# A change to a kernel

A Trainium2 kernel in raw Bass. Each change is traced through the code before it is run; then its result is given, and at the end why.

## The inputs

From the reference program:

~~~python
D_MODEL = 1024
BATCH = 1
SEQ = 256
DEPTH = 1
DEC_BATCH = 1
DEC_SEQ = 512
PAST_LEN = 128
DIFF_HEADS = 4
DIFF_HEAD_DIM = 64
DIFF_WIDTH = DIFF_HEADS * 2 * DIFF_HEAD_DIM
NA_HEADS = 8
NA_HEAD_DIM = 64
NA_WIDTH = NA_HEADS * NA_HEAD_DIM
GRID_W = 64
NA_WIN_ROWS = 8
NA_WIN_COLS = 16
NA_QCB = NA_WIN_COLS
NA_KCB = 2 * NA_WIN_COLS
NA_NCB = GRID_W // NA_QCB
GATE_WIDTH = 2 * D_MODEL
IN_SPLITS = [DIFF_WIDTH, 2 * DIFF_WIDTH, 3 * DIFF_WIDTH, 3 * DIFF_WIDTH + NA_WIDTH, 3 * DIFF_WIDTH + 2 * NA_WIDTH, 3 * DIFF_WIDTH + 3 * NA_WIDTH]
IN_WIDTH = 3 * DIFF_WIDTH + 3 * NA_WIDTH + GATE_WIDTH
T5_BUCKETS = 32
T5_MAX_DIST = 128
Q_BLOCK = 128
N_EXPERTS = 16
EXPERT_FF = 2816
CAPACITY_FACTOR = 2
EPS = 1e-6
kernel_name = "hybrid_diffattn_natten_ec_encoder"
_drawn_inputs = setup_inputs
def setup_inputs(seed: int = 0) -> dict:
    key = jax.random.key(seed)
    ks = jax.random.split(key, 24)
    f32 = jnp.float32
    def nrm(k, shape, scale):
        return scale * jax.random.normal(k, shape, f32)
    def gain(k, shape):
        return 1.0 + 0.02 * jax.random.normal(k, shape, f32)
    return {
        "x_prompt": nrm(ks[0], (BATCH, SEQ, D_MODEL), 1.0),
        "x_sample": nrm(ks[1], (DEC_BATCH, DEC_SEQ, D_MODEL), 1.0),
        "norm1_g": gain(ks[2], (DEPTH, D_MODEL)),
        "w_in": nrm(ks[3], (DEPTH, D_MODEL, IN_WIDTH), D_MODEL ** -0.5),
        "diff_q_norm": gain(ks[4], (DEPTH, DIFF_HEAD_DIM)),
        "diff_k_norm": gain(ks[5], (DEPTH, DIFF_HEAD_DIM)),
        "lambda_q1": nrm(ks[6], (DEPTH, DIFF_HEAD_DIM), 0.1),
        "lambda_k1": nrm(ks[7], (DEPTH, DIFF_HEAD_DIM), 0.1),
        "lambda_q2": nrm(ks[8], (DEPTH, DIFF_HEAD_DIM), 0.1),
        "lambda_k2": nrm(ks[9], (DEPTH, DIFF_HEAD_DIM), 0.1),
        "diff_subln_g": gain(ks[10], (DEPTH, 2 * DIFF_HEAD_DIM)),
        "rel_bias": nrm(ks[11], (T5_BUCKETS, DIFF_HEADS), 0.2),
        "na_q_norm": gain(ks[12], (DEPTH, NA_HEAD_DIM)),
        "na_k_norm": gain(ks[13], (DEPTH, NA_HEAD_DIM)),
        "na_rpb": nrm(ks[14], (DEPTH, NA_HEADS, 2 * NA_WIN_ROWS - 1, 2 * NA_WIN_COLS - 1), 0.2),
        "w_branch_diff": nrm(ks[15], (DEPTH, DIFF_WIDTH, D_MODEL), DIFF_WIDTH ** -0.5),
        "w_branch_na": nrm(ks[16], (DEPTH, NA_WIDTH, D_MODEL), NA_WIDTH ** -0.5),
        "w_out": nrm(ks[17], (DEPTH, D_MODEL, D_MODEL), D_MODEL ** -0.5),
        "norm2_g": gain(ks[18], (DEPTH, D_MODEL)),
        "w_router": nrm(ks[19], (DEPTH, D_MODEL, N_EXPERTS), D_MODEL ** -0.5),
        "w_expert_gate": nrm(ks[20], (DEPTH, N_EXPERTS, D_MODEL, EXPERT_FF), D_MODEL ** -0.5),
        "w_expert_up": nrm(ks[21], (DEPTH, N_EXPERTS, D_MODEL, EXPERT_FF), D_MODEL ** -0.5),
        "w_expert_down": nrm(ks[22], (DEPTH, N_EXPERTS, EXPERT_FF, D_MODEL), EXPERT_FF ** -0.5),
    }
def setup_inputs(seed=0):
    import zlib
    import numpy as np
    out = dict(_drawn_inputs(seed))
    spreads = {}
    factors = {'norm1_g': 2.838,
     'diff_q_norm': 4.521,
     'diff_k_norm': 3.909,
     'lambda_q1': 3.732,
     'lambda_k2': 8.0,
     'diff_subln_g': 4.205,
     'na_q_norm': 8.0,
     'na_k_norm': 8.0,
     'na_rpb': 2.69,
     'norm2_g': 3.677}
    for name, (base, spread) in spreads.items():
        noise = np.random.default_rng([zlib.crc32(name.encode()), seed]).standard_normal(out[name].shape)
        drawn = base * np.exp(spread * noise) if base else spread * noise
        out[name] = __import__('jax').numpy.asarray(drawn.astype(out[name].dtype))
    for name, factor in factors.items():
        out[name] = (out[name] * factor).astype(out[name].dtype)
    return out
~~~

## The kernel

This version passes the check below. Parts that the changes do not touch are left out, as marked.

~~~python
import math
from contextlib import ExitStack
import concourse.bass as bass
from concourse import mybir
P = 128
D = 1024
SP_, SS = 256, 512
N = SP_ + SS
NT = N // P
KD = D // P
HW = 512
FF = 2816
E = 16
# ... lines 14 to 16 left out
CP, CS = 2 * SP_ // E, 2 * SS // E
CAP = CP + CS
# ... lines 19 to 33 left out
C_ID, C_TOK, C_SLOT, C_POW = 0, 128, 134, 198
# ... lines 35 to 43 left out
        _at = CHUNKS[-1][2] + CHUNKS[-1][3] if CHUNKS else 0
        CHUNKS.append((_stage, _kind, _at, 1 if _kind[:2] == "br" else 2))
UNITS = CHUNKS[-1][2] + CHUNKS[-1][3]
OUT_ORDER = [(0, 0), (1, 0), (0, 1), (1, 1)] + [(_t, _c) for _t in range(2, NT) for _c in range(2)]
# ... lines 48 to 53 stand in the diff
for _kind, _q in (("gate", 0), ("up", 0), ("gate", 1), ("up", 1), ("down", 0), ("gate", 2), ("up", 2), ("down", 1), ("down", 2)):
    XU += [(_kind, _q, _c) for _c in range(len((DT if _kind == "down" else KT)[_q]))]
NXU = len(XU)
# ... lines 57 to 70 left out
def encoder(nc, x_prompt, x_sample, x_turned, w_in, vectors, lambdas, bias_diff, bias_prompt, bias_sample, w_branch_diff, w_branch_na,
            w_out, norm2_g, w_expert_gate, w_expert_up, w_expert_down, consts, y_prompt, y_sample):
    ctx = ExitStack()
    with ctx:
        BASE = -(-nc.sbuf_base // 64) * 64
        def at(name, off, cols, parts=P, dt=F32):
            return nc.alloc_sbuf_tensor_at(name, [parts, cols], dt, offset=BASE + 4 * off)[:, :]
# ... lines 78 to 83 left out
        idxf = at("idxf", 856, E + 1, CAP)
        gate_s = at("gate_s", 880, E + 1, CAP)
# ... lines 86 to 88 left out
        xv = at("x", 960, NT * D).rearrange("p (t d) -> p t d", t=NT)
# ... lines 90 to 110 left out
        xT = at("xT", 31680, KD * N).rearrange("p (k n) -> p k n", k=KD)
# ... lines 112 to 120 left out
        tn = at("tn", 19392, 2048).rearrange("p (b n) -> p b n", b=2)
        tT = at("tT", 21440, 2048).rearrange("p (b k n) -> p b k n", b=2, k=KD)
        g2b = at("g2b", 40896, 1024)
        G = at("G", 27072, 4 * E * 64, dt=BF16).rearrange("p (b e s) -> p b e s", b=4, e=E)
        rk = at("rk", 29120, 64).rearrange("p (t e) -> p t e", t=4)
        R = at("R", 29216, 128).rearrange("p (t e c) -> p t e c", t=4, c=2)
# ... lines 127 to 142 stand in the diff
        xTl = at("xT_low", 26304, KD * CAP, dt=F32R)
        hidh = at("hidden_high", 48192, 2 * FT * CAP, dt=F32R).rearrange("p (b n) -> p b n", b=2)
        hidl = at("hidden_low", 49728, 2 * FT * CAP, dt=F32R).rearrange("p (b n) -> p b n", b=2)
        ye = at("y_rows", 30208, D, CAP)
        xraw = at("x_w_raw", 31680, RAWS * XUNIT).rearrange("p (b n) -> p b n", b=RAWS)
        xe = at("gathered", 44736, D, CAP)
        hid = at("hidden", 45760, PF, CAP)
        sg = at("silu", 46784, PF, CAP)
        ident = cst[:, C_ID:C_ID + 128]
        tokid = cst[:, C_TOK:C_TOK + NT]
# ... lines 153 to 155 left out
        rs = small[:, 32:64].rearrange("p (b n) -> p b n", b=4)
        nss = small[:, 64:70]
        nrs = small[:, 72:78]
# ... lines 159 to 168 left out
        rsm = small[:, 136:142]
        rrs = small[:, 144:150]
        m8 = small[0:E, 152:160]
        one = small[0:E, 168:169]
        zero = small[0:E, 169:170]
        aff = small[:, 200:296].rearrange("p (t e) -> p t e", t=NT)
        PS = ctx.enter_context(nc.psum_tensor("PS", [P, 8, 512], F32))
        gate_sums = PS[0:CAP, 0:2, :].rearrange("p b n -> p (b n)")
        up_sums = PS[0:CAP, 2:4, :].rearrange("p b n -> p (b n)")
        t_dram = nc.dram_tensor("t_dram", [N, D], F32, kind="Internal").ap()
        v_dram = nc.dram_tensor("v_dram", [SS, HW], F32, kind="Internal").ap()
        s_x = [sem(f"x_loaded{t}") for t in range(NT)]
# ... lines 181 to 189 left out
        s_dv = sem("dve_chain")
# ... lines 191 to 198 left out
        x_split = sem("x_unit_split_ready")
        x_used = sem("x_unit_used")
        sems = {}
        def S(stage, name):
            k = f"{stage}_{name}"
            if k not in sems:
                sems[k] = sem(k)
            return sems[k]
        chain_count = [0]
        def xsrc(a, b, t):
            return a[t * P:(t + 1) * P, :] if t < 2 else b[(t - 2) * P:(t - 1) * P, :]
# ... lines 210 to 225 left out
        def out_done(eng, t, c):
            eng.wait_ge(w_prod, NT * OUT + 2 * OUT_ORDER.index((t, c)) + 2)
# ... lines 228 to 248 left out
        def _(sp):
# ... lines 250 to 257 left out
            def load_unit(n, src):
                if n == UNITS - 1:
                    stage_done(sp, 5)
                    sp.dma_start(w_last, src.rearrange("p (k c) -> p k c", k=4)).then_inc(S("o", "last_unit_loaded"), 16)
                    return
                if n >= 2:
                    sp.wait_ge(w_split, n - 1)
                sp.dma_start(wraw[:, n % 2], src.rearrange("p (k c) -> p k c", k=4)).then_inc(w_loaded[n % 2], 16)
            sp.dma_start(rows, vectors).then_inc(s_rows, 16)
            first = src_of("pd", "q", 0).rearrange("p (k c) -> p k c", k=4)
            for k in range(4):
                sp.dma_start(xT[:, k, :], x_turned[:, k, :]).then_inc(S("n1", f"xT_loaded{k}"), 16)
                sp.dma_start(wraw[:, 0, k], first[:, k]).then_inc(S("n1", f"w_loaded{k}"), 16)
            for i in range(2, 4):
                sp.dma_start(xT[:, 2 * i:2 * i + 2, :], x_turned[:, 2 * i:2 * i + 2, :]).then_inc(s_xT[i], 16)
            load_unit(1, src_of("pd", "q", 1))
            for t in range(NT):
                sp.dma_start(xv[:, t, :], xsrc(x_prompt, x_sample, t)).then_inc(s_x[t], 16)
            for stage, kind, u0, nu in CHUNKS:
                for u in range(max(u0, 2), u0 + nu):
                    load_unit(u, src_of(stage, kind, u - u0))
                if kind == "gate_d0":
                    grid = v_dram.rearrange("(r c) n -> r c n", c=GW)
                    for half in range(2):
                        for t in range(2 + 2 * half, 4 + 2 * half):
                            sp.wait_ge(S("pn", "pused"), 2 * NT + V_ORDER["pn"].index(t) + 1)
                            sp.dma_start(v_dram[(t - 2) * P:(t - 1) * P, :], vv[:, t, :]
                                         ).then_inc(s_vst[half], 16)
                    for half, j in ((0, 0), (0, 1), (1, 0), (1, 1), (0, 2), (0, 3), (1, 2), (1, 3)):
                        c0 = WINDOWS[j]
                        sp.wait_ge(s_vst[max(half, j // 2)], 32)
                        sp.dma_start(vw[j // 2][:, j % 2, half, :], grid[4 * half:4 * half + 4, c0:c0 + 32, :]
                                     ).then_inc(s_vw[j // 2], 16)
# ... lines 291 to 297 stand in the diff
            with sp.Fori(0, E) as e:
                for w, (kind, q, c) in enumerate(XU):
                    sp.wait_ge(x_split, e * NXU + w + 1)
                    b = w % RAWS
                    sp.dma_start(xraw[:, b, 0:unit_width(w)], unit_source(e, w)).then_inc(x_loaded[b], 16)
        @block.gpsimd
        def _(pool):
# ... lines 305 to 324 left out
            rsqrt(nrs, nss, NT, S("n1", "ss"), 1, S("n1", "rs"))
            def norm_rs(stage, jobs, w):
                for j in range(jobs):
                    rsqrt(rs[:, j % 4, 0:w], ss[:, j % 4, 0:w], w, S(stage, "ss"), j + 1, S(stage, "rs"))
# ... lines 329 to 339 left out
            norm_rs("pn", 12, 8)
            norm_rs("yd", NT, 4)
            for h in range(2, 8):
# ... lines 343 to 358 stand in the diff
                    part = r3[:, :, :, m, :]
                    pool.wait_ge(S("rt", "pool"), chain[0])
                    i = g.tensor_copy(part, r)
                    if m < 2:
                        i.then_inc(S("rt", "pool"), 1)
                        pool.wait_ge(S("rt", "pool"), chain[0] + 1)
                        g.tensor_tensor(r, r, part, ALU.subtract).then_inc(S("rt", "pool"), 1)
# ... lines 366 to 377 stand in the diff
            nc.gpsimd.tensor_tensor(xl[:, 0, 0:n], xraw[:, 0, 0:n], xh[:, 0, 0:n].bitcast(F32), ALU.subtract
                                    ).then_inc(x_split, 1)
            pool.wait_ge(S("n2", "stored0"), 48)
            pool.wait_ge(S("n2", "stored1"), 48)
            pool.wait_ge(S("rt", "tables"), 1)
            def gather(e):
                col = min(e, E - 1) + 1
                pool.indirect_dma_start(xe, None, t_dram, bass.IndirectOffsetOnAxis(ap=idxi[:, col:col + 1], axis=0)
                                        ).then_inc(S("x", "xe"), 16)
            def scatter(e):
                pool.wait_ge(S("x", "ye"), e + 2)
                for y, rows, idx in ((y_sample, ye[0:CS, :], idxs), (y_prompt, ye[CS:CAP, :], idxp)):
# ... lines 390 to 392 left out
                pool.sem_inc(S("x", "ye_free"), 1)
            pool.sem_inc(S("x", "ye_free"), 2)
# ... lines 395 to 397 left out
            pool.dma_start(idxp, idxi[CS:CAP, :]).then_inc(S("x", "idxp"), 16)
# ... lines 399 to 401 left out
            pool.wait_ge(S("x", "residual_stored"), 16 * NT)
# ... lines 403 to 411 left out
        def _(pe):
            mm = nc.tensor.matmul
            pe.sem_inc(x_used, SPLITS)
            def split_product(out, sh, sl, mh, ml, first, last):
                mm(out, sh, mh, start=first, stop=False)
                mm(out, sh, ml, start=False, stop=False)
                return mm(out, sl, mh, start=False, stop=last)
# ... lines 419 to 423 left out
                i.then_inc(S(stage, done), 1)
            def chunk_steps(chunks):
                return [(c, u, t) for c in range(len(chunks)) for u in range(chunks[c][3]) for t in range(NT)]
# ... lines 427 to 433 stand in the diff
                    bank_free(c, t)
                for k in range(4):
                    i = split_product(PS[:, t, :], sh[:, 4 * u + k, tile * P:(tile + 1) * P],
# ... lines 437 to 473 left out
            def attend(br, stage, following):
# ... lines 475 to 477 left out
                L = ATT[br]
                for step in range(len(L) + 5):
                    if step == 2:
                        chunk_product([c for c in CHUNKS if c[0] == stage], 2, 1, NT - 1, hTh, hTl, None)
                    if step < len(L):
                        c, qt, t0, nt = L[step]
# ... lines 484 to 495 left out
                    if 0 <= a < len(L):
                        h, qt, t0, nt = L[a]
# ... lines 498 to 514 left out
                    if 0 <= a < len(L):
                        h, qt, t0, nt = L[a]
                        if a == 0:
                            pe.wait_ge(S(stage, "pused"), 3 * NT)
                        pe.wait_ge(S(br, "probs" if br == "diff" else "exp"), a + 1)
# ... lines 520 to 533 left out
            def g_bank_free(c, t):
                if c > 0:
                    kind = chunks[c - 1][1]
                    pe.wait_ge(S("g", "sig" if kind[:4] == "gate" else "mul"), NT * ((c - 1) // 2) + t + 1)
# ... lines 538 to 571 left out
            def out_product(t, c, u, ks=range(4)):
                n = OUT_ORDER.index((t, c))
                bank = out_bank(t, c)
                if u == 0:
                    pe.wait_ge(*((S("g", "mul"), 3 * NT + bank + 1) if n < 2 else (S("o", "added"), n - 1)))
                if t == 0:
                    pe.wait_ge(w_split, OUT + 2 * c + u + 1)
                if c == 0:
                    pe.wait_ge(S("o", "tev"), u * NT + t + 1)
                uh, ul = split_slot(OUT + 2 * c + u)
                for k in ks:
                    i = split_product(PS[:, bank, :], hTh[:, 4 * u + k, t * P:(t + 1) * P],
                                      hTl[:, 4 * u + k, t * P:(t + 1) * P], uh[:, k], ul[:, k],
                                      u == 0 and k == 0, u == 1 and k == 3)
                if ks[-1] == 3:
                    i.then_inc(w_prod, 1)
            def out(t, c):
                for u in range(2):
                    out_product(t, c, u)
            def transpose_x(t, halves=(0, 1)):
                for q in halves:
                    pe.wait_ge(S("o", "added"), OUT_ORDER.index((t, q)) + 1)
                    if t > 0:
                        pe.wait_ge(S("n2", "tev"), 2 * (t - 1) + q + 1)
                    else:
                        pe.wait_ge(S("g", "mul"), 3 * NT + 4)
                    for k in range(4):
                        i = nc.tensor.transpose(PS[:, 2 + q, k * P:(k + 1) * P],
                                                xv[:, t, (4 * q + k) * P:(4 * q + k + 1) * P], ident)
                    i.then_inc(S("n2", "tr"), 1)
            def router_logits(t, ks=range(KD)):
                if ks[0] == 0:
                    pe.wait_ge(*((S("rt", "exp"), t - 1) if t >= 2 else (S("g", "mul"), 4 * NT)))
                    pe.wait_ge(S("rt", "weights"), 1)
                for k in ks:
                    if k % 4 == 0:
                        pe.wait_ge(*((S("n2", "tev"), 2 * t + k // 4 + 1) if (t, k) != (NT - 1, 4) else
                                     (S("n2", "last_tev"), 1)))
                    i = mm(PS[:, 4 + t % 2, 0:E], tT[:, t % 2, k, :], wrt_v[:, k, :], start=k == 0, stop=k == KD - 1)
                if ks[-1] == KD - 1:
                    i.then_inc(S("rt", "logits"), 1)
            def transpose_aff(t):
                pe.wait_ge(S("rt", "aff"), t + 1)
                pe.wait_ge(*((S("rt", "copied"), t - 1) if t >= 2 else (S("o", "tev"), 2 * NT)))
                nc.tensor.transpose(PS[0:E, 6 + t % 2, 0:P], aff[:, t, :], ident).then_inc(S("rt", "affT"), 1)
            def transpose_rank(bank, cum, nt, val):
                pe.wait_ge(S("rt", "rank"), val)
                for t in range(nt):
                    i = nc.tensor.transpose(PS[:, bank, t * E:(t + 1) * E], cum[:, t * P:(t + 1) * P], ident[0:E, 0:E])
                i.then_inc(S("rt", "rkT"), 1)
# ... lines 622 to 625 left out
            router_logits(0)
            transpose_x(1)
            out(2, 1)
            router_logits(1)
            transpose_aff(0)
# ... lines 631 to 682 stand in the diff
                                            xe[:, (4 * q + k) * P:(4 * q + k + 1) * P], ident[0:CAP, 0:CAP])
                i.then_inc(S("x", "misc"), 1)
            table_products(0)
            table_products(1)
            pe.wait_ge(S("rt", "tables"), 1)
            pe.wait_ge(S("x", "xe"), 16)
            for q in range(PRE):
# ... lines 690 to 695 stand in the diff
            with pe.Fori(0, E) as e:
                for w, (kind, q, c) in enumerate(XU):
                    b = w % SPLITS
                    pe.wait_ge(x_split, e * NXU + w + 1 + RAWS)
                    if kind == "down":
# ... lines 701 to 704 left out
                        for f in range(nf):
                            g = f0 + f
                            for half in range(2):
                                cols = slice(half * 512, (half + 1) * 512)
                                i = split_product(PS[0:CAP, 4 + half, :], hT[0][:, q % 2, g, :], hT[1][:, q % 2, g, :],
# ... lines 710 to 739 left out
        def _(act):
            a_ = nc.scalar.activation
            unit = [0]
            def split_units(upto):
                while unit[0] < min(upto, UNITS):
# ... lines 745 to 753 left out
                    a_(split_slot(n)[0], w_last if n == UNITS - 1 else wraw[:, n % 2], ACT.Copy).then_inc(w_high, 1)
                    unit[0] += 1
            act.wait_ge(s_rows, 16)
            for k in range(KD):
                act.wait_ge(*((S("n1", f"xT_loaded{k}"), 16) if k < 4 else (s_xT[k // 2], 16)))
                a_(hTh[:, k, :], xT[:, k, :], ACT.Copy, scale=g1[:, k:k + 1]).then_inc(S("n1", "high"), 1)
                if k < 4:
                    act.wait_ge(S("n1", f"w_loaded{k}"), 16)
                    a_(wh[:, 0, k], wraw[:, 0, k], ACT.Copy).then_inc(S("n1", "w_high"), 1)
            unit[0] = 1
            split_units(2)
            for t in range(NT):
                act.wait_ge(s_x[t], 16)
                if t > 0:
                    act.wait_ge(S("n1", "sq"), t)
                a_(junk, xv[:, t, :], ACT.Square, accum_out=nss[:, t:t + 1]).then_inc(S("n1", "sq"), 1)
            act.wait_ge(S("n1", "sq"), NT)
            act.wait_ge(S("n1", "high"), KD)
            act.sem_inc(s_pha, 1)
            def square(stage, j, src, scale=1.0):
                if j >= 2:
                    act.wait_ge(S(stage, "ss"), j - 1)
                a_(sq[:, j % 2, :], src, ACT.Square, scale=scale).then_inc(S(stage, "sq"), 1)
            def evac_t(stage, jt, g0):
# ... lines 778 to 781 left out
                if c == 0 and stage == "pn" and t >= 2:
                    for row in range(2):
                        r = 2 * (t - 2) + row
                        into = qT[:, :, SP_:N].rearrange("p c (j r q) -> p c r j q", j=4, r=8)[:, :, r]
                        i = a_(into, src.rearrange("p c (r j q) -> p c r j q", r=2, j=4)[:, :, row], ACT.Copy,
                               scale=gain)
# ... lines 788 to 792 left out
            def project(stage, g0):
                chunks = [c for c in CHUNKS if c[0] == stage]
                jt = 0
                for c, (_, kind, u0, nu) in enumerate(chunks):
# ... lines 797 to 808 left out
                    if stage == "pd" and c == 1:
                        act.wait_ge(s_lam, 1)
                        a_(lam[:, 2:4], lam[:, 0:2], ACT.Exp).then_inc(s_lae, 1)
# ... lines 812 to 818 left out
                act.sem_inc(s_pha, 1)
            def attend(br):
                L = ATT[br]
                maps, turned = (sT, aT) if br == "diff" else (s_na, aT_na)
                for step in range(len(L) + 5):
# ... lines 824 to 826 left out
                    if a < len(L):
# ... lines 828 to 833 left out
                        i.then_inc(S(br, "exp"), 1)
                    a = step - 3
                    if 0 <= a < len(L):
# ... lines 837 to 840 left out
                        a_(turned[:, a % 2, 0:n], PS[:, 4 + a % 2, 0:n], ACT.Copy).then_inc(S(br, "aT"), 1)
                    a = step - 5
                    if br == "diff" and a >= 0:
                        h, qt, t0, nt = L[a]
                        act.wait_ge(S(br, "pv"), a + 1)
                        a_(y_tok[br][:, t0 + qt, h * P:(h + 1) * P], PS[:, 6 + a % 2, 0:P], ACT.Copy,
                           scale=ri[:, a % 8, 0:1]).then_inc(S(br, "out"), 1)
                act.wait_ge(S(br, "aT"), len(L))
                act.sem_inc(s_pha, 1)
            act.wait_ge(S("n1", "rs"), 1)
# ... lines 851 to 855 left out
            def high_t(stage, jt, dst, signal, val, gain=None):
                act.wait_ge(signal, val)
                src = PS[:, 6 + jt % 2, :].rearrange("p (c n) -> p c n", c=4)
                if len(dst.shape) == 4:
                    src = PS[:, 6 + jt % 2, :].rearrange("p (c r q) -> p c r q", c=4, r=8)
                i = a_(dst, src, ACT.Copy) if gain is None else a_(dst, src, ACT.Copy, scale=gain)
# ... lines 862 to 866 left out
            for c, (_, kind, u0, nu) in enumerate(chunks):
                split_units(u0 + nu + 1)
                if kind[:4] == "gate":
                    half = int(kind[6])
                    for t in range(NT):
                        cols = slice(t * P, (t + 1) * P)
                        if kind == "gate_d0":
                            high_t("g", t, yTh[:, :, cols], S("g", "yd_t"), t + 1, gains[:, 2:3])
                        elif kind == "gate_n0":
                            dst = yTh[:, :, cols] if t < 2 else window_order(yTh[:, :, SP_:N])[:, :, t - 2]
                            high_t("g", NT + t, dst, S("g", "yn_t"), t + 1)
                        elif kind == "gate_n1":
                            merged_high(t)
                        product_done(act, chunks[c], t)
# ... lines 881 to 887 stand in the diff
                split_units(u0 + nu + 2)
            act.wait_ge(S("g", "sig"), 4 * NT)
            act.sem_inc(s_pha, 1)
# ... lines 891 to 894 left out
            def square_x(t):
                act.wait_ge(S("o", "added"), max(OUT_ORDER.index((t, c)) for c in range(2)) + 1)
                if t >= 2:
                    act.wait_ge(S("n2", f"stored{t % 2}"), 16 * (t // 2))
                a_(tn[:, t % 2, :], xv[:, t, :], ACT.Square, accum_out=nss2[:, t:t + 1]).then_inc(S("n2", "sq"), 1)
            def turned_x(t, halves=(0, 1)):
                for q in halves:
                    act.wait_ge(S("n2", "tr"), 2 * t + q + 1)
                    if t >= 2:
                        act.wait_ge(S("rt", "logits"), t - 1)
                    a_(tT[:, t % 2, 4 * q:4 * q + 4, :], PS[:, 2 + q, :].rearrange("p (k n) -> p k n", k=4), ACT.Copy
                       ).then_inc(S("n2", "tev"), 1)
            def exp_logits(t):
                act.wait_ge(S("rt", "shift"), t + 1)
                a_(aff[:, t, :], PS[:, 4 + t % 2, 0:E], ACT.Exp, bias=rmx[:, t:t + 1], scale=nrs2[:, t:t + 1],
                   accum_out=rsm[:, t:t + 1]).then_inc(S("rt", "exp"), 1)
            square_x(0)
            square_x(1)
            turned_x(0)
            turned_x(1)
            exp_logits(0)
# ... lines 916 to 926 stand in the diff
            square_x(5)
            exp_logits(5)
            def unit_high(e, w):
# ... lines 930 to 932 left out
                a_(xh[:, w % SPLITS, 0:n], xraw[:, w % RAWS, 0:n], ACT.Copy).then_inc(x_high, 1)
            out_done(act, NT - 1, 1)
            unit_high(0, 0)
            for b in range(2):
                act.wait_ge(S("n2", f"stored{b}"), 48)
            for w in range(1, SPLITS):
                unit_high(0, w)
            def misc_high(what, j, n, bank):
                act.wait_ge(S("x", "misc"), n)
                if what == "tokens":
                    dst, c0, w = xTh, j * 4 * CAP, 4 * CAP
                else:
                    part, f0, nf = hidden_round(j)
                    dst, c0, w = hidh[:, part % 2, :], f0 * CAP, nf * CAP
                a_(dst[:, c0:c0 + w], PS[:, bank, 0:w], ACT.Copy).then_inc(S("x", "misc_high"), 1)
            for q in range(PRE):
                misc_high("tokens", q, q + 1, 6 + q)
            def expert_body(e, last):
                for u in range(NXU):
# ... lines 952 to 960 left out
                    if u == 0:
                        act.wait_ge(x_used, e * NXU + SPLITS)
                        act.wait_ge(S("x", "ye_free"), e + 1)
                        a_(ye.rearrange("p (h d) -> p h d", h=2), PS[0:CAP, 4:6, :], ACT.Copy,
                           scale=gate_s[:, bass.ds(e, 1)]).then_inc(S("x", "ye"), 1)
                    if kind == "gate" and c == len(KT[q]) - 1:
# ... lines 967 to 970 left out
                        a_(sg[:, 0:w], gate_sums[:, 0:w], ACT.Silu).then_inc(S("x", "silu"), 1)
# ... lines 972 to 976 left out
            a_(ye.rearrange("p (h d) -> p h d", h=2), PS[0:CAP, 4:6, :], ACT.Copy,
               scale=gate_s[:, E:E + 1]).then_inc(S("x", "ye"), 1)
        @block.vector
        def _(dve):
            v = nc.vector
            def link(ins):
                chain_count[0] += 1
                ins.then_inc(s_dv, 1)
                dve.wait_ge(s_dv, chain_count[0])
# ... lines 986 to 995 left out
            dve.sem_inc(x_split, RAWS - 1)
            dve.wait_ge(s_rows, 16)
            def mean_eps(out, in_, w, done):
                return v.tensor_scalar(out, in_, 1.0 / w, EPS, ALU.mult, ALU.add).then_inc(done, 1)
# ... lines 1000 to 1007 left out
            dve.sem_inc(w_split, 1)
# ... lines 1009 to 1013 left out
            dve.sem_inc(s_phd, 1)
# ... lines 1015 to 1036 left out
            def scale_q(stage, j, dst, src, heads, hd):
                dve.wait_ge(S(stage, "rs"), j + 1)
# ... lines 1039 to 1042 left out
            def scale_proj(stage, j):
                if j >= 2:
                    dve.wait_ge(S(stage, "tr"), j - 1)
                dve.wait_ge(S(stage, "rs"), j + 1)
                r = rs[:, j % 4, 0:8].unsqueeze(2).to_broadcast((P, 8, 64))
                v.scalar_tensor_tensor(qn[:, j % 2, :].rearrange("p (h d) -> p h d", h=8),
                                       PS[:, j % NT, :].rearrange("p (h d) -> p h d", h=8), nrs[:, j % NT:j % NT + 1],
                                       r, ALU.mult, ALU.mult).then_inc(S(stage, "qn"), 1)
                dve.wait_ge(S(stage, "qn"), j + 1)
                dve.sem_inc(S(stage, "pused"), 1)
# ... lines 1053 to 1065 left out
            def project(stage):
# ... lines 1067 to 1089 left out
                dve.sem_inc(s_phd, 1)
            def attend(br):
                L = ATT[br]
                maps = sT if br == "diff" else s_na
                for step in range(len(L) + 5):
# ... lines 1095 to 1097 left out
                    if a < len(L):
                        h, qt, t0, nt = L[a]
# ... lines 1100 to 1109 left out
                        for m in range(2):
                            table = bias_of(br, h if br == "diff" else 2 * h + m, t0, qt)
                            i = v.tensor_tensor_reduce(
                                out=maps[:, a % 4, m, 0:n], in0=PS[:, 2 * (a % 2) + m, 0:n],
                                in1=table[:, 0:n],
                                scale=-1.0, scalar=3.0e38, op0=ALU.add, op1=ALU.min,
# ... lines 1116 to 1120 left out
                    if br == "na" and 0 <= a < len(L):
                        dve.wait_ge(S(br, "exp"), a + 1)
                        v.reciprocal(ri[:, a % 8, :], sm[:, a % 4, :]).then_inc(S(br, "probs"), 1)
                    a = step - 2
                    if br == "diff" and 0 <= a < len(L):
                        n = L[a][3] * P
                        dve.wait_ge(S(br, "exp"), a + 1)
# ... lines 1128 to 1134 left out
                    if br == "na" and 0 <= a < len(L):
                        h, qt, t0, nt = L[a]
# ... lines 1137 to 1143 left out
                dve.sem_inc(s_phd, 1)
            dve.wait_ge(S("n1", "rs"), 1)
# ... lines 1146 to 1160 left out
            def merged_low(j):
                t, q = j % NT, j // NT
                dst = (slice(None), slice(4 * q, 4 * q + 4), slice(t * P, (t + 1) * P))
                low_t("o", j, hTl[dst], hTh[dst])
            chunks = [c for c in CHUNKS if c[0] == "g"]
            for c, (_, kind, u0, nu) in enumerate(chunks):
# ... lines 1167 to 1177 left out
                if kind[:2] == "br":
                    half = int(kind[4])
                    for t in range(NT):
                        product_done(dve, chunks[c], t)
                        dve.wait_ge(S("g", "sig"), NT * (c // 2) + t + 1)
                        m = mm_[:, t, half * 512:(half + 1) * 512]
                        if kind[3] == "d":
                            v.tensor_tensor(m, m, PS[:, t, :], ALU.mult).then_inc(S("g", "mul"), 1)
# ... lines 1186 to 1193 left out
            dve.sem_inc(s_phd, 1)
# ... lines 1195 to 1197 left out
            v.tensor_tensor(wrt_v, wrt_v, g2.unsqueeze(2).to_broadcast((P, KD, E)), ALU.mult).then_inc(S("rt", "weights"), 1)
            v.memset(one, 1.0)
            v.memset(zero, 0.0)
            dve.wait_ge(S("rt", "g2"), 16)
            def add_x(t, c):
                out_done(dve, t, c)
                if c == 0:
                    dve.wait_ge(s_x[t], 32)
                xs = xv[:, t, c * 512:(c + 1) * 512]
                v.tensor_tensor(xs, xs, PS[:, out_bank(t, c), :], ALU.add).then_inc(S("o", "added"), 1)
            def mean_x(t):
                dve.wait_ge(S("n2", "sq"), t + 1)
                mean_eps(nss2[:, t:t + 1], nss2[:, t:t + 1], D, S("n2", "ss"))
            def norm_x(t):
# ... lines 1212 to 1233 stand in the diff
                return v.tensor_tensor(out, rank.unsqueeze(2).to_broadcast((P, out.shape[1], w)),
                                       slot1[:, 0:w].unsqueeze(1).to_broadcast((P, out.shape[1], w)), ALU.is_equal)
            def table(p0, w, bank, e0, e1):
# ... lines 1237 to 1242 stand in the diff
            mean_x(0)
            norm_x(0)
            add_x(1, 1)
# ... lines 1246 to 1248 left out
            softmax(0)
            add_x(2, 1)
            mean_x(2)
            norm_x(2)
            softmax(1)
# ... lines 1254 to 1311 stand in the diff
                low(xl[:, w % SPLITS, 0:n], xraw[:, w % RAWS, 0:n], xh[:, w % SPLITS, 0:n]).then_inc(x_split, 1)
            def misc_low(what, j, n, n_high, bank):
                dve.wait_ge(S("x", "misc_high"), n_high)
                if what == "tokens":
                    dh, dl, c0, w = xTh, xTl, j * 4 * CAP, 4 * CAP
                else:
                    part, f0, nf = hidden_round(j)
                    dh, dl, c0, w = hidh[:, part % 2, :], hidl[:, part % 2, :], f0 * CAP, nf * CAP
                low(dl[:, c0:c0 + w], PS[:, bank, 0:w], dh[:, c0:c0 + w]).then_inc(S("x", "misc_read"), 1)
            for q in range(PRE):
                misc_low("tokens", q, q + 1, q + 1, 6 + q)
# ... lines 1323 to 1329 stand in the diff
            def expert_body(e, last):
                for u in range(NXU):
                    kind, q, c = XU[u]
                    if kind == "up" and c == len(KT[q]) - 1:
# ... lines 1334 to 1336 left out
                        v.tensor_tensor(hid[:, 0:w], sg[:, 0:w], up_sums[:, 0:w], ALU.mult
# ... lines 1338 to 1377 left out
    at = 127 - np.arange(P)[:, None] + np.arange(BW)[None, :]
# ... lines 1379 to 1437 left out
~~~

## The check

Each version is built for the chip and then run in the instruction-level simulator with its race detector on. The run must end, and the outputs must be finite and agree with the reference within bounds. A version can fail by a data race, a semaphore race, a deadlock, NaN or inf, wrong values, a read of memory that it has not written, or a refusal by the build. The simulator fills memory that was never written with NaN and refuses most reads of bytes that still belong to an earlier tile.

## Change 1, to the kernel above

~~~diff
--- before.py
+++ after.py
@@ -48,6 +48,8 @@
 START_EARLY = 5
 LAG = {"pd": 3, "pn": 2}
 V_ORDER = {"pd": [0, 1, 2, 3, 4, 5], "pn": [2, 3, 4, 5, 0, 1]}
+TILE = [2, 3, 4, 5, 0, 1]
+NS = SS // P
 KT = {0: [(0, 3), (3, 3), (6, 2)], 1: [(0, 3), (3, 3), (6, 2)], 2: [(0, 4), (4, 4)]}
 DT = {0: [(0, 3), (3, 3), (6, 2)], 1: [(0, 3), (3, 3), (6, 2)], 2: [(0, 3), (3, 3)]}
 XU = []
@@ -127,16 +129,15 @@
         R3 = at("R_parts", 29408, 384, dt=BF16).rearrange("p (t e m c) -> p t e m c", t=4, e=E, m=3)
         G0 = at("G_first", 29696, 4 * 64, dt=BF16).rearrange("p (t s) -> p t s", t=4)
         affT = at("affT", 41920, 768, E)
-        work_p = at("work_prompt", 42688, 256, E)
-        selT_p = at("selT_prompt", 42944, 256, E)
-        cumT_p = at("cumT_prompt", 43200, 256, E)
-        G_p = at("G_prompt", 42688, 2 * E * 32, dt=BF16).rearrange("p (t e s) -> p t e s", t=2, e=E)
-        R_p = at("R_prompt", 43456, 64).rearrange("p (t e c) -> p t e c", t=2, c=2)
-        R3_p = at("R_parts_prompt", 43520, 192, dt=BF16).rearrange("p (t e m c) -> p t e m c", t=2, e=E, m=3)
-        rk_p = at("rk_prompt", 43616, 32).rearrange("p (t e) -> p t e", t=2)
-        work = at("work", 49472, 512, E)
-        selT = at("selT", 50240, 512, E)
-        cumT = at("cumT", 51008, 512, E)
+        work = at("work", 42688, 512, E)
+        cumT = at("cumT", 43200, 512, E)
+        work_p = at("work_prompt", 49472, 256, E)
+        cumT_p = at("cumT_prompt", 49984, 256, E)
+        G_p = at("G_prompt", 51328, 2 * E * 32, dt=BF16).rearrange("p (t e s) -> p t e s", t=2, e=E)
+        G0_p = at("G_first_prompt", 51840, 2 * 32, dt=BF16).rearrange("p (t s) -> p t s", t=2)
+        R_p = at("R_prompt", 51872, 64).rearrange("p (t e c) -> p t e c", t=2, c=2)
+        R3_p = at("R_parts_prompt", 51936, 192, dt=BF16).rearrange("p (t e m c) -> p t e m c", t=2, e=E, m=3)
+        rk_p = at("rk_prompt", 52032, 32).rearrange("p (t e) -> p t e", t=2)
         xl = at("x_w_low", 7104, SPLITS * XUNIT, dt=F32R).rearrange("p (b n) -> p b n", b=SPLITS)
         xh = at("x_w_high", 16320, SPLITS * XUNIT, dt=F32R).rearrange("p (b n) -> p b n", b=SPLITS)
         xTh = at("xT_high", 25536, KD * CAP, dt=F32R)
@@ -291,7 +292,7 @@
                 if kind == "gate_n1":
                     sp.wait_ge(S("g", "yn_t"), NT)
                     for t in range(NT):
-                        sp.dma_start(xv[:, t, :], xsrc(x_prompt, x_sample, t)).then_inc(s_x[t], 16)
+                        sp.dma_start(xv[:, t, :], xsrc(x_prompt, x_sample, TILE[t])).then_inc(s_x[t], 16)
             stage_done(sp, 6)
             sp.wait_ge(S("o", "m_t"), 2 * NT)
             sp.wait_ge(w_high, UNITS - 1)
@@ -343,16 +344,17 @@
                 load_sample(h)
             pool.wait_ge(S("o", "m_t"), 2 * NT)
             pool.dma_start(g2b, norm2_g.to_broadcast((P, D))).then_inc(S("rt", "g2"), 16)
-            def normed(t):
+            def inverse(t):
                 rsqrt(nrs2[:, t:t + 1], nss2[:, t:t + 1], 1, S("n2", "ss"), t + 1, S("n2", "rs"))
+            def store(t):
                 pool.wait_ge(S("n2", "hn"), t + 1)
-                pool.dma_start(t_dram[t * P:(t + 1) * P, :], tn[:, t % 2, :]).then_inc(S("n2", f"stored{t % 2}"), 16)
-                pool.dma_start(xsrc(y_prompt, y_sample, t), xv[:, t, :]).then_inc(S("x", "residual_stored"), 16)
+                pool.dma_start(t_dram[TILE[t] * P:(TILE[t] + 1) * P, :], tn[:, t % 2, :]).then_inc(S("n2", f"stored{t % 2}"), 16)
+                pool.dma_start(xsrc(y_prompt, y_sample, TILE[t]), xv[:, t, :]).then_inc(S("x", "residual_stored"), 16)
             def parts(r, r3, t0, nt):
                 g = nc.gpsimd
                 pool.wait_ge(S("rt", "aff"), t0 + nt)
                 g.tensor_copy(r[:, :, :, 1], aff[:, t0:t0 + nt, :]).then_inc(S("rt", "pool"), 1)
-                g.tensor_copy(r[:, :, :, 0], tokid[:, t0:t0 + nt].unsqueeze(2).to_broadcast((P, nt, E))
+                g.tensor_copy(r[:, :, :, 0], tokid[:, TILE[t0]:TILE[t0] + nt].unsqueeze(2).to_broadcast((P, nt, E))
                               ).then_inc(S("rt", "pool"), 1)
                 chain[0] += 2
                 for m in range(3):
@@ -366,12 +368,14 @@
                         chain[0] += 2
                 i.then_inc(S("rt", "parts"), 1)
             chain = [0]
-            for t in range(3):
-                normed(t)
-            parts(R_p, R3_p, 0, 2)
-            for t in range(3, NT):
-                normed(t)
-            parts(R, R3, 2, 4)
+            for t in range(NT - 1):
+                inverse(t)
+                store(t)
+            out_done(pool, NT - 1, 0)
+            parts(R, R3, 0, NS)
+            inverse(NT - 1)
+            parts(R_p, R3_p, NS, NT - NS)
+            store(NT - 1)
             pool.wait_ge(x_split, RAWS)
             n = unit_width(0)
             pool.wait_ge(x_high, 1)
@@ -427,7 +431,7 @@
             def chunk_product(chunks, c, u, t, sh, sl, bank_free):
                 stage, kind, u0, nu = chunks[c]
                 n = u0 + u
-                tile = V_ORDER[stage][t] if kind == "v" else t
+                tile = TILE[t] if stage == "g" else V_ORDER[stage][t] if kind == "v" else t
                 if t == 0:
                     pe.wait_ge(w_split, n + 1)
                 if u == 0:
@@ -631,52 +635,58 @@
             out(3, 0)
             transpose_x(2)
             transpose_aff(1)
-            out(3, 1)
+            out_product(3, 1, 0)
             router_logits(2)
-            out(4, 0)
-            transpose_x(3)
+            transpose_x(3, (0,))
+            out_product(3, 1, 1)
+            out_product(4, 0, 0, range(2))
+            transpose_x(3, (1,))
             transpose_aff(2)
-            transpose_rank(7, cumT_p, 2, 1)
+            out_product(4, 0, 0, range(2, 4))
+            router_logits(3)
+            out_product(4, 0, 1, range(2))
+            transpose_aff(3)
+            out_product(4, 0, 1, range(2, 4))
             out(4, 1)
-            router_logits(3)
             out_product(5, 0, 0)
             transpose_x(4)
-            pe.wait_ge(S("rt", "rk"), 1)
-            transpose_aff(3)
-            pe.wait_ge(S("rt", "parts"), 1)
-            pe.wait_ge(S("rt", "G_prompt"), 1)
-            pe.wait_ge(S("rt", "copied"), 3)
-            for t in range(2):
-                for e in range(E):
-                    i = mm(PS[CS:CAP, 6, 6 * e:6 * e + 6], G_p[:, t, e, :], R3_p[:, t, e].rearrange("p m c -> p (m c)"),
-                           start=(t == 0 and e == 0), stop=t == 1, skip_group_check=True)
-            i.then_inc(S("rt", "slots_prompt"), 1)
             out_product(5, 0, 1)
             router_logits(4)
             out_product(5, 1, 0)
             transpose_x(5, (0,))
-            pe.wait_ge(S("rt", "table_prompt"), 1)
-            transpose_aff(4)
             out_product(5, 1, 1, range(2))
             router_logits(5, range(4))
+            transpose_aff(4)
             out_product(5, 1, 1, range(2, 4))
             transpose_x(5, (1,))
             router_logits(5, range(4, KD))
             transpose_aff(5)
+            pe.wait_ge(S("rt", "copied"), NT - 1)
+            transpose_rank(6, cumT, NS, 1)
+            transpose_rank(2, cumT_p, NT - NS, 2)
             pe.wait_ge(S("rt", "copied"), NT)
-            transpose_rank(6, cumT, 4, 2)
+            pe.wait_ge(S("rt", "parts"), 1)
+            pe.wait_ge(S("rt", "G_first"), 1)
+            for t in range(NS):
+                mm(PS[0:CS, 7, 0:6], G0[:, t, :], R3[:, t, 0].rearrange("p m c -> p (m c)"), start=t == 0, stop=t == NS - 1)
             pe.wait_ge(S("rt", "parts"), 2)
-            pe.wait_ge(S("rt", "G_first"), 1)
-            for t in range(4):
-                i = mm(PS[0:CS, 7, 0:6], G0[:, t, :], R3[:, t, 0].rearrange("p m c -> p (m c)"), start=t == 0, stop=t == 3)
+            pe.wait_ge(S("rt", "G_first_prompt"), 1)
+            for t in range(NT - NS):
+                i = mm(PS[CS:CAP, 7, 0:6], G0_p[:, t, :], R3_p[:, t, 0].rearrange("p m c -> p (m c)"), start=t == 0,
+                       stop=t == NT - NS - 1)
             i.then_inc(S("rt", "first_slots"), 1)
             def table_products(t):
                 pe.wait_ge(S("rt", "G"), t + 1)
                 for e in range(1, E):
-                    i = mm(PS[0:CS, 3, 6 * e:6 * e + 6], G[:, t, e, :], R3[:, t, e].rearrange("p m c -> p (m c)"),
+                    mm(PS[0:CS, 3, 6 * e:6 * e + 6], G[:, t, e, :], R3[:, t, e].rearrange("p m c -> p (m c)"),
                            start=(t == 0 and e == 1), stop=t == 3, skip_group_check=True)
-                if t == 3:
-                    i.then_inc(S("rt", "slots"), 1)
+            def prompt_products():
+                pe.wait_ge(S("rt", "G_prompt"), 1)
+                for t in range(NT - NS):
+                    for e in range(1, E):
+                        i = mm(PS[CS:CAP, 3, 6 * e:6 * e + 6], G_p[:, t, e, :], R3_p[:, t, e].rearrange("p m c -> p (m c)"),
+                               start=(t == 0 and e == 1), stop=t == NT - NS - 1, skip_group_check=True)
+                i.then_inc(S("rt", "slots"), 1)
             def transpose_tokens(q):
                 for k in range(4):
                     i = nc.tensor.transpose(PS[:, 6 + q % 2, k * CAP:(k + 1) * CAP],
@@ -690,6 +700,7 @@
                 transpose_tokens(q)
             table_products(2)
             table_products(3)
+            prompt_products()
             pe.wait_ge(S("x", "misc_read"), PRE)
             xT = [a.rearrange("p (k s) -> p k s", k=KD) for a in (xTh, xTl)]
             hT = [a.rearrange("p b (f s) -> p b f s", f=FT) for a in (hidh, hidl)]
@@ -881,7 +892,7 @@
                         if kind == "gate_n1":
                             act.wait_ge(S("g", "mul"), 2 * NT + t + 1)
                         dst = mm_[:, t, half * 512:(half + 1) * 512] if kind[5] == "d" else sg_n[:, t, :]
-                        a_(dst, PS[:, t, :], ACT.Sigmoid, scale=nrs[:, t:t + 1]).then_inc(S("g", "sig"), 1)
+                        a_(dst, PS[:, t, :], ACT.Sigmoid, scale=nrs[:, TILE[t]:TILE[t] + 1]).then_inc(S("g", "sig"), 1)
                 if kind == "br_n1":
                     for j in range(NT, NT + 4):
                         merged_high(j)
@@ -916,11 +927,12 @@
             square_x(2)
             exp_logits(1)
             turned_x(2)
+            exp_logits(2)
+            turned_x(3, (0,))
             square_x(3)
-            exp_logits(2)
-            turned_x(3)
+            turned_x(3, (1,))
+            exp_logits(3)
             square_x(4)
-            exp_logits(3)
             turned_x(4)
             exp_logits(4)
             turned_x(5, (0,))
@@ -1212,22 +1224,27 @@
                 dve.wait_ge(S("n2", "rs"), t + 1)
                 v.scalar_tensor_tensor(tn[:, t % 2, :], xv[:, t, :], nrs2[:, t:t + 1], g2b, ALU.mult, ALU.mult
                                        ).then_inc(S("n2", "hn"), 1)
-            def softmax(t):
+            def softmax(t, end=True):
+                dve.wait_ge(S("n2", "rs"), t + 1)
                 dve.wait_ge(S("rt", "logits"), t + 1)
                 r = slice(t, t + 1)
                 link(v.tensor_reduce(rmx[:, r], PS[:, 4 + t % 2, 0:E], AX.X, ALU.max, negate=True))
                 v.tensor_tensor(rmx[:, r], rmx[:, r], nrs2[:, r], ALU.mult).then_inc(S("rt", "shift"), 1)
-                dve.wait_ge(S("rt", "exp"), t + 1)
-                link(v.reciprocal(rrs[:, r], rsm[:, r]))
-                v.tensor_scalar(aff[:, t, :], aff[:, t, :], rrs[:, r], None, ALU.mult).then_inc(S("rt", "aff"), 1)
+                if end:
+                    softmax_end(t)
             def keep_aff(t):
                 dve.wait_ge(S("rt", "affT"), t + 1)
                 v.tensor_copy(affT[:, t * P:(t + 1) * P], PS[0:E, 6 + t % 2, 0:P]).then_inc(S("rt", "copied"), 1)
             def top_round(first, lo, hi, out):
+                top_values(first, lo, hi, out)
+                take_top(first, lo, hi, out)
+            def top_values(first, lo, hi, out):
                 link(v.max(m8, affT[:, lo:hi] if first else out))
+            def take_top(first, lo, hi, out):
                 link(v.match_replace(out, m8, affT[:, lo:hi] if first else out, -1.0))
-            def ranks(out, sel, cum, w):
-                link(v.tensor_tensor(sel, out, zero.to_broadcast((E, w)), ALU.is_lt))
+            def selected(out, w):
+                link(v.tensor_tensor(out, out, zero.to_broadcast((E, w)), ALU.is_lt))
+            def ranks(sel, cum, w):
                 link(v.tensor_tensor_scan(cum, one.to_broadcast((E, w)), sel, 0.0, ALU.mult, ALU.add))
                 v.tensor_tensor(cum, cum, sel, ALU.mult).then_inc(S("rt", "rank"), 1)
             def one_hot(out, rank, w):
@@ -1237,6 +1254,13 @@
                 tab = PS[p0:p0 + w, bank, 6 * e0:6 * e1].rearrange("p (e m c) -> p e c m", m=3, c=2)
                 v.tensor_reduce(idxf[p0:p0 + w, e0 + 1:e1 + 1], tab[:, :, 0, :], AX.X, ALU.add)
                 return v.tensor_reduce(gate_s[p0:p0 + w, e0 + 1:e1 + 1], tab[:, :, 1, :], AX.X, ALU.add)
+            def softmax_end(t):
+                r = slice(t, t + 1)
+                dve.wait_ge(S("rt", "exp"), t + 1)
+                link(v.reciprocal(rrs[:, r], rsm[:, r]))
+                v.tensor_scalar(aff[:, t, :], aff[:, t, :], rrs[:, r], None, ALU.mult).then_inc(S("rt", "aff"), 1)
+            def sample_round(r):
+                top_round(r == 0, 0, SS, work)
             add_x(0, 0)
             add_x(1, 0)
             add_x(0, 1)
@@ -1254,58 +1278,65 @@
             add_x(3, 0)
             keep_aff(0)
             keep_aff(1)
-            dve.wait_ge(S("rt", "copied"), 2)
-            for r in range(CP // 8):
-                top_round(r == 0, 0, SP_, work_p)
+            softmax(2)
             add_x(3, 1)
             mean_x(3)
+            keep_aff(2)
             norm_x(3)
-            ranks(work_p, selT_p, cumT_p, SP_)
-            softmax(2)
+            softmax(3)
+            keep_aff(3)
+            dve.wait_ge(S("rt", "copied"), NS)
+            sample_round(0)
             add_x(4, 0)
-            keep_aff(2)
-            dve.wait_ge(S("rt", "rkT"), 1)
-            v.tensor_copy(rk_p, PS[:, 7, 0:2 * E].rearrange("p (t e) -> p t e", t=2)).then_inc(S("rt", "rk"), 1)
-            dve.wait_ge(S("rt", "rk"), 1)
-            for t in range(2):
-                i = one_hot(G_p[:, t], rk_p[:, t, :], CP)
-            i.then_inc(S("rt", "G_prompt"), 1)
+            sample_round(1)
+            sample_round(2)
             add_x(4, 1)
+            sample_round(3)
             mean_x(4)
+            sample_round(4)
             norm_x(4)
-            softmax(3)
+            sample_round(5)
             add_x(5, 0)
-            keep_aff(3)
-            v.memset(idxf[:, 0:1], 0.0)
-            v.memset(gate_s[:, 0:1], 0.0)
-            dve.wait_ge(S("rt", "slots_prompt"), 1)
-            table(CS, CP, 6, 0, E).then_inc(S("rt", "table_prompt"), 1)
             softmax(4)
-            keep_aff(4)
+            sample_round(6)
             add_x(5, 1)
+            top_values(False, 0, SS, work)
             dve.wait_ge(S("n2", "tr"), 2 * NT)
             v.tensor_copy(tT[:, (NT - 1) % 2, 4:8, :], PS[:, 3, :].rearrange("p (k n) -> p k n", k=4)
                           ).then_inc(S("n2", "last_tev"), 1)
             mean_x(5)
+            take_top(False, 0, SS, work)
+            keep_aff(4)
+            v.memset(idxf[:, 0:1], 0.0)
+            v.memset(gate_s[:, 0:1], 0.0)
+            softmax(5, False)
+            selected(work, SS)
+            softmax_end(5)
             norm_x(5)
-            softmax(5)
             keep_aff(5)
+            ranks(work, cumT, SS)
             dve.wait_ge(S("rt", "copied"), NT)
-            for r in range(CS // 8):
-                top_round(r == 0, SP_, N, work)
-                if r == 0:
-                    dve.sem_inc(x_split, 1)
-            ranks(work, selT, cumT, SS)
+            top_round(True, SS, N, work_p)
+            dve.wait_ge(S("rt", "rkT"), 1)
+            link(v.tensor_copy(rk, PS[:, 6, 0:NS * E].rearrange("p (t e) -> p t e", t=NS)))
+            dve.sem_inc(x_split, 1)
+            for r in range(1, CP // 8):
+                top_round(False, SS, N, work_p)
+            selected(work_p, SP_)
+            ranks(work_p, cumT_p, SP_)
+            one_hot(G0, rk[:, :, 0], CS).then_inc(S("rt", "G_first"), 1)
             dve.wait_ge(S("rt", "rkT"), 2)
-            link(v.tensor_copy(rk, PS[:, 6, 0:4 * E].rearrange("p (t e) -> p t e", t=4)))
-            one_hot(G0, rk[:, :, 0], CS).then_inc(S("rt", "G_first"), 1)
-            dve.wait_ge(S("rt", "table_prompt"), 1)
+            link(v.tensor_copy(rk_p, PS[:, 2, 0:2 * E].rearrange("p (t e) -> p t e", t=2)))
+            one_hot(G0_p, rk_p[:, :, 0], CP).then_inc(S("rt", "G_first_prompt"), 1)
             dve.wait_ge(S("rt", "first_slots"), 1)
-            link(table(0, CS, 7, 0, 1))
+            link(table(0, CAP, 7, 0, 1))
             v.tensor_copy(idxi[:, 0:2], idxf[:, 0:2]).then_inc(S("rt", "tables"), 1)
             dve.wait_ge(S("rt", "gather_issued"), 1)
-            for t in range(4):
+            for t in range(NS):
                 one_hot(G[:, t], rk[:, t, :], CS).then_inc(S("rt", "G"), 1)
+            for t in range(NT - NS):
+                i = one_hot(G_p[:, t], rk_p[:, t, :], CP)
+            i.then_inc(S("rt", "G_prompt"), 1)
             def unit_low(e, w):
                 n = unit_width(w)
                 dve.wait_ge(x_high, e * NXU + w + 1)
@@ -1323,7 +1354,7 @@
             dve.wait_ge(x_split, RAWS + 1)
             unit_low(0, 1)
             dve.wait_ge(S("rt", "slots"), 1)
-            link(table(0, CS, 3, 1, E))
+            link(table(0, CAP, 3, 1, E))
             v.tensor_scalar(idxs, idxf[0:CS, :], float(SP_), None, ALU.subtract)
             v.tensor_copy(idxi[:, 2:E + 1], idxf[:, 2:E + 1]).then_inc(S("rt", "tables"), 1)
             unit_low(0, 2)
~~~

### Trace

1. Hunks in order.
 - TILE=[2,3,4,5,0,1] and NS=4 are added.
 - SBUF: work and cumT (sample) take words 42688 to 43712; work_p is at 49472, cumT_p at 49984, the prompt tables at 51328 to 52064; selT goes; G0_p is new.
 - SP reloads `xv[:, t]` from tile TILE[t].
 - Pool: `normed` becomes `inverse` and `store`, and sample parts precede prompt parts.
 - PE: g products read column tile TILE[t]; the out/router order changes; ranks go to banks 6 and 2, first slots to bank 7, all other slots to bank 3.
 - ACT: sigmoid scale `nrs[TILE[t]]`, new turned_x/square_x order.
 - DVE: split softmax and top-8 rounds, sample first, new one-hots, tables over 0:CAP.

2. Is the permutation consistent? PS[:, t] holds tile TILE[t], its sigmoid uses `nrs[:, TILE[t]]`, and mm_[:, t] is multiplied in the same bank. Merging writes hTh columns t*P and out reads t*P, so xv[:, t] must be tile TILE[t]; the reload gives that. Stores go to TILE[t] in t_dram and y. affT columns 0:512 are then sample and 512:768 prompt, as `top_round(…, 0, SS, …)` and `(…, SS, N, …)` assume. `tokid[:, TILE[t0]:TILE[t0] + nt]` is 2:6 for t0=0 and 0:2 for t0=4. Consistent.

3. Does merging overwrite hTh that a permuted gate_n1 product still needs? Tile 0 is now read at t=4. Merged q=0 writes k 0..3, which only u=0 reads; ACT places merged_high(t) before `product_done(act, chunks[c], t)`, which needs u=1 of t. High 1 therefore follows product (u=1, t=0). Two transpose banks (6 and 7) rule out all the transposes lying in the u=0 pass. Merged q=1 comes in br_n1, after gate_n1. The exact PE placement is left out, but nothing printed shows a conflict.

4. Branch products at t=0 now read yT tile 2 instead of 0. The PE waits for yT (lines 538-571) are left out. Window order scatters each sample query tile over all sample columns, so the sample columns needed waits covering several tiles already; for the d branch this stays unseen. Open, not a finding.

5. SBUF. CAP is 96; FT of 8 gives hidden_low 49728 to 51264. G_p is 1024 bf16 = 512 words, 51328 to 51840; G0_p ends at 51872, R_p 51936, R3_p 52032, rk_p 52064. That is 208256 bytes past BASE, below about 208 KiB by about 4,600 bytes if BASE is excluded from it; BASE and other tensors' ends are not printed. Writers there: R_p after aff 6, the others after keep_aff(5), both later than every out product. work_p and cumT_p overlap hidden buffers that are written only in the expert loop. work begins after keep_aff(3), in words that the prompt scratch already used amid the out products; only 43648 to 43712 is new, written by `ranks(work, cumT, SS)` after add_x(5,1).

6. R and R3 (29216 to 29600) are now written earlier, on aff≥4 instead of 6. May out weights still lie there? `out_done(pool, NT - 1, 0)` waits for product (5,0), the last user of the c=0 units. split_slot is left out; the added wait matches c=0 weights there. rk, G0 and G are written after rkT, behind all out products on PE.

7. Deadlock, first part. OUT_ORDER indices: (2,1)=5, (3,0)=6, (3,1)=7, (4,0)=8, (5,1)=11. PE out_product(3,1,0) needs added≥6, done by add_x(2,1). router_logits(2) needs exp≥1 and tev 5,6; ACT turned_x(2) follows exp 1. DVE softmax(2) needs logits 3, rs 3, exp 3; ACT gives exp 3 straight after turned_x(2). transpose_x(3,(0,)) needs added 7; transpose_x(3,(1,)) needs added 8, which add_x(3,1) gives after softmax(2). ACT waits tr 7, then square_x(3) on added 8, then tr 8. transpose_aff(2) needs aff 3. No cycle.

8. Middle. DVE keep_aff(2) needs affT 3; norm_x(3) needs rs 4 from pool, whose store(2) needs hn 3, already issued. logits(3) needs tev 8; softmax(3) then gives aff 4; PE transpose_aff(3) needs copied≥2. keep_aff(3), sample_round(0), add_x(4,0). PE (5,0,0) needs added 9; transpose_x(4) needs added 10 from add_x(4,1). All are ahead of their consumers.

9. End. softmax(4) precedes add_x(5,1); PE gets logits 5 before (5,1). transpose_x(5,(0,)) needs added 11; ACT turned_x(5,(0,)) follows exp 5. transpose_aff(4) needs aff 5 and copied 3. DVE's tr 12 needs transpose_x(5,(1,)), which needs added 12, already given. softmax(5, False) needs rs 6; pool reaches inverse(5) after parts on aff≥4 and product (5,0). softmax_end(5) needs exp 6, keep_aff(5) affT 6. Ranks: PE rank 1, then rank 2; DVE waits rkT 1 before making rank 2 and rkT 2 after it. Closed.

10. Rounds: sample_round 0..6 plus top_values/take_top is 8 = CS/8; the prompt runs 1+3 = 4 = CP/8. Both halves pass through `link`, and m8 is untouched between them. `selected` writes work in place at identical addresses, linked before the scan, which reads sel and writes cum. It is elementwise over one pattern, not a shifted overlap.

11. PSUM. Bank 6: rank transposes follow copied≥5 (keep_aff(4)). Bank 2: last read by turned_x(5,(0,)), behind tev 11. Bank 7: copied≥6 precedes G0. The G0 and G0_p groups share bank 7, and table_products and prompt_products share bank 3. The Trainium skill's PSUM page says a first matmul clears bits over the bank only in the 32-partition quadrants it writes; rows 0:64 and 64:96 are different quadrants, so neither loses its sum. Bits for later e columns are clear at t=0 and accumulate at t=1..3.

12. Split groups: out_product(4,0,0) in halves restarts only at k==0, and w_prod rises only at k=3, so out_done counts hold. Transposes between halves go to other banks. Logits(5) in bank 5 is split by transpose_aff(4) in bank 6.

13. Tables: `table(0, CAP, 7, 0, 1)` reads rows 0:96, all written before first_slots, as prompt matmuls are last on PE, whose matmuls complete in order. `table(0, CAP, 3, 1, E)` waits slots, which prompt_products raises last. G_prompt is raised on DVE before unit_low. PE waits parts≥2 before R3_p.

14. x_split: 3 at the start, 1 after rkT 1, giving RAWS=4 for SP and pool. Only the time moves.

15. nrs2: `softmax` now waits rs itself, so rmx*nrs2 is ordered behind pool; ACT's use follows shift.

16. Weighing: no printed line shows a cycle, unguarded bank or stale read. The riskiest new access is the early R write, closed by `out_done(pool, NT - 1, 0)` as far as can be seen; the unseen d-branch yT wait is the remaining doubt, and a fault there would be a race. The forecast is a pass.

Verdict before the run: it passes the check (chance of passing: 77 in 100).

### Result

The version passed the check. It also gave the right result on a Trainium2 chip.

## Why change 1 passed

A near version failed with a data race:

~~~text
RaceCondition: Single-core race (core 0)
READ(small_51) without proper synchronization with prior op WRITE(small_51) which is Pool instruction #78, but this READ is only synchronized with Pool instructions through #68.
Prior Instruction I-507 :  PL TensorTensor wait:S[n2_ss]>=6 out=[dt.float32@small_51_set+125:[[320, 128], [1, 1]]] in=[dt.float32@small_51_set+117:[[320, 128], [1, 1]], dt.float32@cst_49_set+198:[[262, 128], [1, 1]]] op=AluOpType.pow  update:S[n2_rs]++1
[cut]
~~~

From that version to this one:

~~~diff
--- before.py
+++ after.py
@@ -1226,4 +1226,5 @@
                                        ).then_inc(S("n2", "hn"), 1)
             def softmax(t, end=True):
+                dve.wait_ge(S("n2", "rs"), t + 1)
                 dve.wait_ge(S("rt", "logits"), t + 1)
                 r = slice(t, t + 1)
~~~

The weak spot is `softmax(5, False)`. In the earlier kernel `norm_x(5)`, with its own wait on `rs`, stood before `softmax(5)` on VectorE, so it ordered the read of `nrs2` behind Pool's `rsqrt`. This change moves `norm_x(5)` behind `softmax_end(5)`. Tiles 0 to 4 still meet `norm_x(t)` before `softmax(t)`, so only t=5 loses that cover.

`dve.wait_ge(S("n2", "rs"), t + 1)` at the head of `softmax` restores it. `inverse(5)` raises `rs` to 6, and `mean_x(5)`, which feeds it, precedes on VectorE. ACT's `exp_logits(5)` reads `nrs2` after `shift`, which follows that wait.

The near version differs by that one line. Its message names Pool's pow with `wait:S[n2_ss]>=6`, which writes one column of `small` and raises `n2_rs`: this is `inverse(5)`. The reader's Pool knowledge stops at #68, short of #78. The message does not name the reader; likely it is `v.tensor_tensor(rmx[:, r], rmx[:, r], nrs2[:, r], ALU.mult)`.

The rule is from the Trainium skill's architecture page: engines run in parallel and only semaphores order them. The message shows the checker applying it.

The trace in hindsight. The forecast was right. Step 15 decided it: "`softmax` now waits rs itself", and "ACT's use follows shift". Step 9 showed that this wait makes no cycle, naming `rs` 6 and what Pool must pass first. Step 15 did not say that `norm_x(5)` had moved behind the read, and step 16 ranked the early R write above it.

Step 5 slips once: `R3_p`, like `R_p`, is written by Pool's `parts` after aff 6, and nothing puts that write after `keep_aff(5)`. Its conclusion holds, since aff 6 already follows every out product on PE. 

Steps 3, 4 and 6 rested on left-out lines: the PE placement of the merge transposes, the yT waits and `split_slot`. In step 14 `RAWS=4` is not printed, though it fits the buffer spacing. The pass settles the open doubts of steps 3, 4 and 5 for the checker, and the chip run gave the right result.

To carry over. When a reorder moves an instruction that carried a semaphore wait behind another reader of the same Pool result on that engine, check that the reader now has the wait itself or still stands behind another wait that covers it, for each tile index separately.
